# A change to a kernel

A Trainium2 kernel in raw Bass. Each change is traced through the code before it is run; then its result is given, and at the end why.

## The inputs

From the reference program:

~~~python
D_MODEL = 1024
BATCH = 1
SEQ = 256
DEPTH = 2
N_HEADS_MLA = 8
MLA_QK_NOPE = 64
MLA_QK_ROPE = 32
MLA_V = 64
MLA_Q_RANK = 768
MLA_KV_RANK = 256
MLA_QK = MLA_QK_NOPE + MLA_QK_ROPE
N_HEADS_SB = 8
SB_HEAD = 64
N_HEADS_MOBA = 8
MOBA_HEAD = 64
MOBA_BLOCK = 256
MOBA_TOPK = 3
MOBA_Q_CHUNK = 32
Q_BLOCK = 128
ROPE_THETA = 500000.0
PARTIAL_ROPE_DIM = MOBA_HEAD // 4
D_FF = 4 * D_MODEL
N_BRANCH = 3
EPS = 1e-6
NEG_INF = -1e30
W_MLA = N_HEADS_MLA * MLA_V
W_SB = N_HEADS_SB * SB_HEAD
W_MOBA = N_HEADS_MOBA * MOBA_HEAD
IN_SPLITS = (MLA_Q_RANK, MLA_KV_RANK, MLA_QK_ROPE, 3 * W_SB, 3 * W_MOBA, N_BRANCH * D_MODEL)
D_IN = sum(IN_SPLITS)
SPLIT_POINTS = [int(v) for v in np.cumsum(IN_SPLITS)[:-1]]
N_A_LAYERS = DEPTH // 2
N_B_LAYERS = DEPTH - N_A_LAYERS
N_DENSE = (DEPTH + 1) // 2
N_MOE = DEPTH // 2
ROPE_THETA_2 = 10000.0
LN_EPS = 1e-5
DN_ALPHA = (2.0 * DEPTH) ** 0.25
DN_BETA = (8.0 * DEPTH) ** -0.25
RET_HEADS = 4
RET_DK = D_MODEL // RET_HEADS
NSA_HEADS = 16
def setup_inputs(seed=0):
    out = dict(first_inputs(seed))
    for name, value in second_inputs(seed + 1).items():
        if name != "x":
            out[name + "_2"] = value
    return out
def setup_inputs(seed=0):
    import zlib
    import numpy as np
    out = dict(_drawn_inputs(seed))
    spreads = {}
    factors = {'norm1_g': 3.93,
     'q_norm_g': 8.0,
     'kv_norm_g': 8.0,
     'ret_gn_g_2': 17.796,
     'cmp_k_pe_2': 8.0,
     'cmp_k_w1_2': 2.858,
     'cmp_v_pe_2': 3.748}
    for name, (base, spread) in spreads.items():
        noise = np.random.default_rng([zlib.crc32(name.encode()), seed]).standard_normal(out[name].shape)
        drawn = base * np.exp(spread * noise) if base else spread * noise
        out[name] = __import__('jax').numpy.asarray(drawn.astype(out[name].dtype))
    for name, factor in factors.items():
        out[name] = (out[name] * factor).astype(out[name].dtype)
    return out
~~~

## The kernel

This version passes the check below. Parts that the changes do not touch are left out, as marked.

~~~python
from contextlib import ExitStack
import numpy as np
import concourse.bass as bass
from concourse import mybir
F32 = mybir.dt.float32
F32R = mybir.dt.float32r
BF16 = mybir.dt.bfloat16
I32 = mybir.dt.int32
ALU = mybir.AluOpType
ACT = mybir.ActivationFunctionType
AX = mybir.AxisListType.X
P = 128
S = 256
NT = S // P
D = 1024
DEPTH = 2
RING = 4
# ... lines 18 to 20 left out
UCOLS = 512
USIZE = UROWS * UCOLS
KB = D // P
# ... lines 24 to 31 left out
EPS, LN_EPS = 1e-6, 1e-5
NEG = -1e30
ALPHA = (2.0 * DEPTH) ** 0.25
RET_H, RET_DK, RET_DV = 4, 256, 512
RET_OUT = [(kg, n) for kg in range(6) for n in (1, 0)]
NSA_H, NSA_G = 16, 4
CMP_LEN, CMP_STRIDE, N_CMP, CMP_HID = 32, 16, 15, 256
# ... lines 39 to 44 stand in the diff
FIRST_LOADS = [m for n in (2, 0) for u in range(4) for m in (4 * n + u, 4 * n + 4 + u)]
def modulation_schedule():
    chunks, after, own = [(0, "b", i * 512, i * 512) for i in range(4)], [-2] * FIRST_MODS, [True] * FIRST_MODS
# ... lines 48 to 60 left out
MOD_CHUNKS, MOD_AFTER, MOD_OWN = modulation_schedule()
# ... lines 62 to 118 left out
class Counts:
# ... lines 120 to 122 left out
    def at(self, name, more=0):
        v = self.n.get(name, 0) + more
        for reg, stride in self.loops:
            if stride.get(name):
                v = reg * stride[name] + v
        return v
    def add(self, name, k=1):
        self.n[name] = self.n.get(name, 0) + k
# ... lines 131 to 152 left out
        unit = self.n["unit"] - 1
# ... lines 154 to 157 left out
    def parity(self, name):
        assert all(s.get(name, 0) % 2 == 0 for _, s in self.loops)
        return self.n.get(name, 0) % 2
# ... lines 161 to 168 left out
    before, loops = dict(c.n), c.loops
# ... lines 170 to 182 left out
def program(nc, a, consts, decays, out):
    ctx = ExitStack()
    with ctx:
# ... lines 186 to 203 left out
        gain_b = sb("gain_b", [P, D])
        att = sb("att", [P, 6144])
        rope_tab = sb("rope_tab", [P, NT, 2 * (16 + 8)])
        st = sb("st", [P, 160])
# ... lines 208 to 212 left out
        zero = sb("zero", [1, UCOLS], BF16)
        posi = sb("posi", [P, NT], I32)
        rounds = sb("rounds", [1, 1], I32)
        ps = ctx.enter_context(nc.psum_tensor("ps", [P, 8, 512], F32))
# ... lines 217 to 225 left out
        onehotT = [sb(f"onehotT{b}", [P, S], F32R) for b in range(2)]
        spare = sb("spare", [P, 3, USIZE])
        eh, el = (sb(f"out_{part}", [P, D], F32R)[:, :] for part in ("hi", "lo"))
        router_h, router_l = (sb(f"router_{part}", [P, KB, N_EXP], F32R)[:, :, :] for part in ("hi", "lo"))
        def k_(name):
            return const[:, CONST_AT[name][0]:CONST_AT[name][1]]
        ident = k_("ident")
# ... lines 233 to 236 left out
        unit_used = sem("unit_used")
# ... lines 238 to 240 left out
        t_ready = sem("t_ready")
        t_hi = sem("t_hi")
        t_lo = sem("t_lo")
# ... lines 244 to 248 left out
        act_ready = sem("act_ready")
# ... lines 250 to 254 left out
        comb_ready = sem("comb_ready")
        comb_free = sem("comb_free")
        gain_a_ready, gain_b_ready = sem("gain_a_ready"), sem("gain_b_ready")
        gain_a_used, gain_b_used = sem("gain_a_used"), sem("gain_b_used")
# ... lines 259 to 264 left out
        out_hi, out_lo = sem("out_hi"), sem("out_lo")
# ... lines 266 to 273 left out
        stored = sem("stored")
# ... lines 275 to 305 left out
        CW = NSA_G * N_CMP
# ... lines 307 to 315 left out
        router = mod_a[:, 512:576].rearrange("p (k n) -> p k n", k=KB)
# ... lines 317 to 322 left out
        CH = NH * N_CMP
# ... lines 324 to 327 left out
        NSA_GROUPS = [(s, kind, t, h0, n) for s in range(2) for kind in range(2) for t, h0, n in HEAD_GROUPS]
# ... lines 329 to 335 left out
        now = [route[:, 80:86], route[:, 86:92]]
# ... lines 337 to 343 left out
        def pe_program(pe, c):
# ... lines 345 to 351 left out
            def source(e):
                c.add("src")
                e.wait_ge(src_ready, c.at("src"))
            def unit(e, lhs, tiles, k0, banks, width, first, last, blocks=UROWS, at=0):
                slot, _ = c.slot()
# ... lines 357 to 373 left out
            def half_unit(e, lhs, t, ahead, k0, bank, width, first, last, blocks=UROWS, at=0):
                slot, _ = c.slot(ahead)
# ... lines 376 to 387 left out
            def by_tile(e, lhs, group, between={}, tell=False):
                for t in range(NT):
                    for i, (k0, banks, width, first, last, blocks, at) in enumerate(group):
# ... lines 391 to 397 left out
                        mm.then_inc(unit_used, 1)
# ... lines 399 to 401 left out
            def tile_turns(src, t):
                def piece(e):
                    source(e)
                    for b in range(0, KB, 4):
                        bank = 6 + c.parity("t")
                        e.wait_ge(t_lo, c.at("t", 1))
                        for j in range(4):
                            tr = e.transpose(ps[:, bank, j * P:(j + 1) * P], src(t, b + j), ident)
                        tr.then_inc(t_ready, 1)
                        c.add("t")
                return piece
            def from_turns(src, second):
                return {(0, 0): [lambda e: e.wait_ge(t_lo, c.at("t", 1))], (0, second): [turned],
# ... lines 415 to 430 left out
            def chunk(e, lhs, tiles, rows, width=UCOLS, k0=0):
                side = c.parity("chunk")
                e.wait_ge(evac_act, c.at("chunk", 1))
                e.wait_ge(evac_dve, c.at("chunk", 1))
                for i in range(units_of(rows)):
# ... lines 436 to 451 stand in the diff
                    e.wait_ge(t_lo, c.at("t", 1))
                    for j in range(2):
                        for t in range(tiles):
                            tr = e.transpose(ps[:, bank, (j * tiles + t) * P:(j * tiles + t + 1) * P],
                                             src(t, b + j), ident)
                    tr.then_inc(t_ready, 1)
                    c.add("t")
            def turned(e):
                e.wait_ge(t_lo, c.at("t", 2))
            def job(e, fill):
                side = c.parity("job")
                name, done = (("job_a", job_act), ("job_d", job_dve))[side]
                e.wait_ge(done, c.at(name, 1))
# ... lines 465 to 467 left out
            def side_job(e, fill):
                e.wait_ge(t_lo, c.at("t", 2))
# ... lines 470 to 474 left out
            def sum_modulation(e):
                n = c.n.get("mod", 0)
                e.wait_ge(t_lo, c.at("t", 2))
                e.wait_ge(job_dve, c.at("job_d", 1))
                e.wait_ge(mod_used, 4 * n + 4)
                e.matmul(ps[:, 7, :], k_("ones"), mod_sum[:, n % 2, :], start=True, stop=True).then_inc(mod_summed, 1)
                c.add("mod")
                c.add("job_d")
            def wide_turns(src, at, d, first, n=2):
                def piece(e):
                    for h in range(first, first + 2 * n, 2):
                        def fill(e, bank):
                            for j in range(2):
                                for t in range(NT):
                                    tr = e.transpose(ps[0:d, bank, (j * NT + t) * P:(j * NT + t + 1) * P],
# ... lines 490 to 514 left out
            def side_turns(g):
                def piece(e):
                    c.add("prob")
                    e.wait_ge(prob_ready, c.at("prob"))
                    for half in range(2):
                        def fill(e, bank):
                            for j in range(4):
                                at = (half * 4 + j) * P
                                tr = e.transpose(ps[:, bank, j * P:(j + 1) * P], side_p[g % 2][:, at:at + P], ident)
# ... lines 524 to 612 left out
            def own_turns(e, i):
                e.wait_ge(own_prob, i + 1)
                for half in range(2):
                    def fill(e, bank):
                        for j in range(4):
                            at = (half * 4 + j) * P
                            tr = e.transpose(ps[:, bank, j * P:(j + 1) * P], own_p[i % 2][:, at:at + P], ident)
# ... lines 620 to 775 left out
                def at(w, *pieces):
                    c.weave.setdefault(base + SIDE + w, []).extend(pieces)
# ... lines 778 to 868 left out
            def retention(e):
# ... lines 870 to 872 left out
                def at(i, *pieces):
                    c.weave.setdefault(i, []).extend(pieces)
                def wide_turn(base, b):
                    def fill(e, bank):
                        for j in range(2):
                            for t in range(NT):
                                tr = e.transpose(ps[:, bank, (j * NT + t) * P:(j * NT + t + 1) * P],
# ... lines 880 to 941 left out
            def sparse_attention(e):
                base, X = c.n.get("unit", 0), (xh, xl, P)
                def src(t, b):
                    return x[:, t, b * P:(b + 1) * P]
                def at(i, *pieces):
                    c.weave.setdefault(base + i, []).extend(pieces)
                def block_turns(w):
                    def piece(e):
# ... lines 950 to 954 left out
                        for g in range(0, NSA_G, 2):
                            def fill(e, bank):
                                for j in range(2):
                                    for t in range(NT):
                                        at = w * 512 + (g + j) * P
                                        tr = e.transpose(ps[:, bank, (j * NT + t) * P:(j * NT + t + 1) * P],
# ... lines 961 to 964 left out
                def hidden_turns(e):
                    for w in range(2):
                        def fill(e, bank):
                            for b in range(2):
                                tr = e.transpose(ps[:, bank, b * CW:(b + 1) * CW], cmp_hid[w][:, b * P:(b + 1) * P],
# ... lines 970 to 1013 left out
                source(e)
                turn(e, lambda t, b: work[:, t, b * P:(b + 1) * P], KB)
                turned(e)
# ... lines 1017 to 1026 stand in the diff
                        for part, r in ((xh, router_h), (xh, router_l), (xl, router_h)):
                            mm = e.matmul(ps[0:N_EXP, bank, 0:S], r[:, b, :], part[:, b, :],
                                          start=n == 0, stop=n == 3 * KB - 1)
                            n += 1
                    return mm
                job(e, fill)
                clear(e)
# ... lines 1034 to 1039 stand in the diff
                        e.matmul(ps[:, bank, 0:N_EXP], k_("earlier"), sel[:, t, :], start=True, stop=t == 0)
                        if t:
                            e.matmul(ps[:, bank, 0:N_EXP], k_("ones"), sel[:, 0, :], start=False, stop=True)
# ... lines 1043 to 1048 stand in the diff
                    def columns(half, part):
                        def fill(e, bank):
# ... lines 1051 to 1057 left out
                    def rows(t):
                        return lambda e: job(e, lambda e, bank: e.transpose(ps[:, bank, 0:P],
                                                                            onehot[b][:, t, :].bitcast(F32), ident))
                    return [columns(half, part) for half in range(2) for part in (xth, xtl)] + [rows(t) for t in range(NT)]
# ... lines 1062 to 1078 stand in the diff
                    before = {4 + i: [piece] for i, piece in enumerate(scatter(1 - b))}
                    before[7].append(lambda e: clear_sums(e, EXPERT))
# ... lines 1081 to 1083 left out
                    else:
# ... lines 1085 to 1088 left out
                        e.sem_inc(pe_tick, 1)
# ... lines 1090 to 1126 left out
            def first_sum(e, half, through, first):
                e.wait_ge(first_used, through)
                e.matmul(ps[:, 2 * half + 1, :], k_("ones"), mod_sum[:, half, :], start=first, stop=True).then_inc(mod_summed, 1)
# ... lines 1130 to 1146 left out
        def act_program(act, c):
            def split(e, ahead):
                slot, _ = c.slot(ahead)
# ... lines 1150 to 1157 left out
            def pass_units(e, n, pieces={}, first=0):
                for i in range(n):
                    split(e, LEAD)
                    c.add("unit")
                    for piece in c.passed():
                        piece(e)
                    for piece in pieces.get(first + i, ()):
                        piece(e)
# ... lines 1166 to 1218 left out
            def vec(e):
                c.add("vec")
                e.wait_ge(vec_ready, c.at("vec"))
# ... lines 1222 to 1378 left out
                def at(w, *pieces):
                    c.weave.setdefault(base + SIDE + w, []).extend(pieces)
# ... lines 1381 to 1460 left out
                def at(i, *pieces):
                    c.weave.setdefault(i, []).extend(pieces)
# ... lines 1463 to 1487 left out
            def sparse_attention(e):
                base = c.n.get("unit", 0)
                def at(i, *pieces):
                    c.weave.setdefault(base + i, []).extend(pieces)
                def twice_values(e):
                    e.drain()
                    e.wait_ge(evac_dve, c.at("chunk", 2))
                    for t in range(NT):
                        src = proj[:, t, 256:512].rearrange("p (g r d) -> p g r d", g=NSA_G, r=1)
                        e.activation(work[:, t, 512:1024].rearrange("p (g r d) -> p g r d", g=NSA_G, r=2),
                                     src.broadcast_to([P, NSA_G, 2, HD]), ACT.Copy).then_inc(key_ready, 1)
                def rounded(w):
                    def piece(e):
                        vec(e)
                        e.activation(flat_h[w], flat[w], ACT.Copy).then_inc(act_ready, 1)
                    return piece
                def gelu(w):
                    def piece(e):
                        e.wait_ge(unit_used, c.at("unit", RING - 1))
# ... lines 1507 to 1509 left out
                    return lambda e: jobs(e, own_head_turns(plain)[n:n + 2])
# ... lines 1511 to 1516 stand in the diff
                at(8, rounded(1))
# ... lines 1518 to 1520 left out
                at(24, heads(6))
# ... lines 1522 to 1527 stand in the diff
                        continue
                    side = c.parity("chunk")
                    c.add("chunk")
                    at_, through = NSA_COLUMNS[name], c.at("unit", RING)
                    def evacuate(e, side=side, at_=at_, through=through):
                        e.wait_ge(unit_used, through)
# ... lines 1534 to 1542 left out
            def shift_copy(w, g):
                def copy(e, bank):
                    src = ps[:, bank, :].rearrange("p (g s) -> p g s", g=2)
                    e.activation(kv_shift[w][0:HD, g:g + 2, :], src[0:HD], ACT.Copy)
                    return e.activation(kv_shift[w][HD:P, g:g + 2, 0:S - 1], src[HD:P, :, 1:S], ACT.Copy)
# ... lines 1548 to 1557 stand in the diff
                e.activation(rt[:, 0:16], rt[:, 0:16], ACT.Exp).then_inc(act_ready, 1)
                jobs(e, [plain(place[:, t, :], lambda bank: ps[:, bank, 0:16]) for t in range(NT)])
                vec(e)
# ... lines 1561 to 1567 stand in the diff
                    step(e, hidden_e[0], EXPERT, {} if last else gather_pieces(jobs, gather_jobs(plain, 1 - b)))
                    loop(e, c, D_FFE // 512 - 3, lambda e, s: step(e, hidden_e[0], EXPERT))
                    if not last:
                        step(e, hidden_e[0], EXPERT)
                    else:
# ... lines 1573 to 1578 stand in the diff
                    activate(e, EXPERT)
                    def two(e, i):
# ... lines 1581 to 1588 left out
            act.activation(c_col[:, :], st[:, 16:24], ACT.Silu).then_inc(act_ready, 1)
            vec(act)
            act.activation(st[:, 32:128], st[:, 32:128], ACT.Sin).then_inc(act_ready, 1)
# ... lines 1592 to 1595 left out
            act.activation(st[:, 8:10], st[:, 0:2], ACT.Sqrt, bias=k_("eps"), scale=1.0 / D).then_inc(act_ready, 1)
            for u in range(LEAD - 1):
                split(act, u)
            turn(act, xh, KB, by_tile=(0,))
            split(act, LEAD - 1)
            for l in range(DEPTH):
                layer(act, l)
            retention(act)
# ... lines 1604 to 1611 stand in the diff
            return {0: [of(0)], 1: [of(1)], 2: [of(2)], 3: [of(3)], 6: [of(4)], 7: [of(5)]}
        def gather_jobs(plain, b):
            out_ = []
            for half in range(2):
                for part in range(2):
# ... lines 1617 to 1634 left out
        vec_ready_last, last_root = sem("vec_ready_last"), sem("last_root")
        def dve_program(dve, c):
            def split(e, ahead):
                slot, _ = c.slot(ahead)
                src = expert_raw[c.expert_slot(ahead)[0]] if c.expert_slot(ahead) else raw[:, c.raw_slot(ahead)[0], :]
                e.wait_ge(split_hi, c.at("unit", ahead + 1))
                e.tensor_tensor(wlo[:, slot, :], src, whi[:, slot, :].bitcast(F32),
                                ALU.subtract).then_inc(split_lo, 1)
# ... lines 1643 to 1645 left out
            def add_modulation(e, m):
# ... lines 1647 to 1650 left out
                else:
                    r = RAW_OF_MOD[m]
                    w = raw[:, r % RING, :].rearrange("p (j n) -> p j n", j=UROWS)
                    e.wait_ge(raw_ready[r % RING], r // RING * 16 + 16)
# ... lines 1655 to 1664 left out
            def take_modulation(e):
                n = c.n.get("mod", 0)
                l, name, to, _ = MOD_CHUNKS[n]
# ... lines 1668 to 1672 left out
            def pass_units(e, n, pieces={}, first=0):
                for i in range(n):
                    split(e, LEAD)
                    c.add("unit")
                    for piece in c.passed():
                        piece(e)
                    for piece in pieces.get(first + i, ()):
                        piece(e)
# ... lines 1681 to 1732 left out
            def to_act(e):
                e.drain().then_inc(vec_ready, 1)
            def from_act(e):
                c.add("act")
                e.wait_ge(act_ready, c.at("act"))
            def to_pe(e):
                e.drain().then_inc(src_ready, 1)
# ... lines 1740 to 1746 left out
            def take_gain(e, which, loads=1):
                name, ready = (("ga", gain_a_ready), ("gb", gain_b_ready))[which]
                c.add(name, loads)
                e.wait_ge(ready, c.at(name) * 16)
# ... lines 1751 to 1765 left out
            def turn_first(e):
                turn(e, xh, xl, KB, by_tile=(0,))
# ... lines 1768 to 1883 left out
            def layer(e, l):
                base = c.n.get("unit", 0)
                def at(w, *pieces):
                    c.weave.setdefault(base + SIDE + w, []).extend(pieces)
# ... lines 1888 to 2016 left out
                def norm_by_tile(e, columns, scaled, normed):
# ... lines 2018 to 2028 left out
                    e.wait_ge(unit_used, c.at("unit", RING + 2))
# ... lines 2030 to 2036 left out
                def projected(t, n):
# ... lines 2038 to 2042 left out
                    if t:
                        e.sem_inc(evac_dve, 1)
                    if t and n:
                        e.sem_inc(bias_used[1], 1)
# ... lines 2047 to 2053 left out
                def from_mlp(e):
                    def columns(t, n):
# ... lines 2056 to 2059 left out
                        if t and n:
                            e.sem_inc(evac_dve, 1)
# ... lines 2062 to 2074 left out
                    if l + 1 == DEPTH:
                        e.sem_inc(gain_a_used, 1)
                    c.add("chunk")
                mlp(e, (yh, yl), D_FF, RELU2, from_mlp)
# ... lines 2079 to 2115 stand in the diff
                e.drain()
                if t and n:
                    e.sem_inc(evac_dve, 1)
                e.bn_stats(st[:, 32 + 12 * t + 6 * n:38 + 12 * t + 6 * n], x[:, t, w])
            def tile_deviation(e, t):
                e.drain()
                e.bn_aggr(st[:, 64 + 2 * t:66 + 2 * t], st[:, 32 + 12 * t:44 + 12 * t])
                e.drain()
                e.tensor_scalar(st[:, t:t + 1], st[:, 65 + 2 * t:66 + 2 * t], LN_EPS, None, ALU.add)
                to_act(e)
            def normed_tile(e, t):
                e.scalar_tensor_tensor(x[:, t, :], x[:, t, :], st[:, 64 + 2 * t:65 + 2 * t], gain_a[:, :],
                                       ALU.subtract, ALU.mult)
# ... lines 2129 to 2134 stand in the diff
                take_gain(e, 1)
                for n in range(2):
                    if n not in done:
                        tile_done(e)
                        add_columns(e, 0, n, src(0, n))
                tile_deviation(e, 0)
                normed_tile(e, 0)
                if 0 not in done:
                    e.wait_ge(unit_used, c.at("unit", RING + units // 2 - 1))
                    add_columns(e, 1, 0, src(1, 0))
                pass_units(e, 1)
                turn_first(e)
                e.wait_ge(unit_used, c.at("unit", RING + units - 2))
                add_columns(e, 1, 1, src(1, 1))
                tile_deviation(e, 1)
                if units > 2:
                    pass_units(e, 1)
                normed_tile(e, 1)
                if units > 2:
                    pass_units(e, 1)
                c.add("chunk")
                e.sem_inc(gain_a_used, 1)
                e.sem_inc(gain_b_used, 1)
# ... lines 2158 to 2172 left out
                def at(i, *pieces):
                    c.weave.setdefault(i, []).extend(pieces)
# ... lines 2175 to 2258 left out
            def sparse_attention(e):
                base = c.n.get("unit", 0)
                def at(i, *pieces):
                    c.weave.setdefault(base + i, []).extend(pieces)
# ... lines 2263 to 2335 left out
                at(33, heads(0))
# ... lines 2337 to 2342 stand in the diff
                        continue
                    side = c.parity("chunk")
                    c.add("chunk")
                    at_, through = NSA_COLUMNS[name], c.at("unit", RING)
                    def evacuate(e, side=side, at_=at_, through=through):
# ... lines 2348 to 2350 left out
                        e.wait_ge(unit_used, through)
# ... lines 2352 to 2357 left out
                to_pe(e)
                turn(e, yh, yl, KB)
                def read(e, b):
                    return e.scalar_tensor_tensor(x[:, :, 0:512], x[:, :, 0:512], ALPHA, ps[:, b:b + 2, :], ALU.mult, ALU.add)
# ... lines 2362 to 2368 stand in the diff
                n = NH * N_CMP
# ... lines 2370 to 2399 left out
            def own_attention(e):
# ... lines 2401 to 2410 left out
                def output(i):
                    s, kind, t, _, _ = NSA_GROUPS[i]
# ... lines 2413 to 2427 left out
                for i in range(NSA_STEPS + 3):
# ... lines 2429 to 2438 left out
                        jobs(e, own_prob_turns(plain, i - 1))
# ... lines 2440 to 2455 stand in the diff
                for t in range(NT):
# ... lines 2457 to 2472 left out
                for t in range(NT):
# ... lines 2474 to 2479 stand in the diff
                e.drain()
                e.tensor_reduce(rt[:, 34:36], gate, AX, ALU.add)
                e.drain()
                e.reciprocal(rt[:, 36:38], rt[:, 34:36])
# ... lines 2484 to 2488 left out
                e.tensor_reduce(rt[:, 38:39], place[:, 0, N_EXP:2 * N_EXP], AX, ALU.max)
                e.drain()
# ... lines 2491 to 2497 stand in the diff
                e.sem_inc(rounds_ready, 1)
                n_rounds = 1 if e is SILENT else e.value_load(rounds[0:1, 0:1], min_val=1, max_val=2)
                def tokens_of(e, i, b):
                    at = bass.ds(i, 1)
                    e.tensor_copy(now[b][:, 0:2].rearrange("p (t o) -> p t o", o=1), place[:, :, at])
                    e.tensor_copy(now[b][:, 2:4].rearrange("p (t o) -> p t o", o=1), sel[:, :, at])
                    e.tensor_copy(now[b][:, 4:6].rearrange("p (t o) -> p t o", o=1), gate[:, :, at])
                    e.drain()
                    for t in range(NT):
                        e.tensor_scalar(onehot[b][:, t, :], k_("iota"), now[b][:, t:t + 1], now[b][:, 2 + t:3 + t],
# ... lines 2508 to 2527 stand in the diff
                    pieces[8].append(lambda e: e.drain())
# ... lines 2529 to 2642 left out
            dve.drain().then_inc(gain_a_used, 1)
# ... lines 2644 to 2654 left out
                layer(dve, l)
            retention(dve)
# ... lines 2657 to 2665 stand in the diff
            def load(e, src):
                slot, _ = c.raw_slot()
# ... lines 2668 to 2682 left out
            def buffer_free(e, r):
# ... lines 2684 to 2686 left out
                elif before >= 0:
                    e.wait_ge(split_lo, before - sum(o < before for o in MOD_OF_RAW) + 1 + RING)
            def ada_rows(m):
                l, _, _, first = MOD_CHUNKS[m // 4]
# ... lines 2691 to 2696 left out
            def load_modulation(e, m):
                r = RAW_OF_MOD[m]
                buffer_free(e, r)
                e.dma_start(raw[:, r % RING, :].rearrange("p (j n) -> p j n", j=UROWS),
                            ada_rows(m)).then_inc(raw_ready[r % RING], 16)
            def load_expert(e, src, first=False):
                at, _ = c.expert_slot()
                e.wait_ge(split_lo, c.at("unit", 1 if first else 1 + RING - EXPERT_RING))
# ... lines 2705 to 2788 left out
            sp.dma_start(const[:, 0:NFIRST], consts[:, 0:NFIRST]).then_inc(const_ready, 16)
# ... lines 2790 to 2793 left out
            for i, m in enumerate(FIRST_LOADS):
                sp.dma_start(first_raw[m].rearrange("p (j n) -> p j n", j=UROWS), ada_rows(m)).then_inc(first_ready[m], 16)
                if i == 7:
                    sp.dma_start(x[:, :, :], a["x"].rearrange("o (t p) n -> p (o t) n", p=P)).then_inc(x_ready, 16)
            sp.wait_ge(raw_cleared, 1)
# ... lines 2799 to 2806 left out
            for name, i in NSA_UNITS:
# ... lines 2808 to 2814 left out
                load(sp, rows(w, i * UROWS * P)[:, :, first:first + width])
# ... lines 2816 to 2824 stand in the diff
            def after(e, used, name):
                c.add(name)
                e.wait_ge(used, c.at(name))
                e.sem_inc(pool_tick, 1)
            pool.memset(zero[:, :], 0.0).then_inc(zero_ready, 1)
            for s, n in ((split_lo, RING), (unit_used, RING), (evac_act, 2), (evac_dve, 2), (t_lo, 2), (job_act, 1),
                         (job_dve, 1), (comb_free, 2), (gain_a_used, 1), (gain_b_used, 1), (bias_used[1], 1), (bias_used[2], 1),
                         (mod_used, FIRST_MODS)):
                pool.sem_inc(s, n)
# ... lines 2834 to 2838 left out
            def layer(e, l):
                load_bias(e, l, 1)
                after(e, gain_b_used, "gb")
                e.dma_start(gain_b[:, 0:768], broadcast(a["q_norm_g"][l], 768)).then_inc(gain_b_ready, 16)
                e.dma_start(gain_b[:, 768:1024], broadcast(a["kv_norm_g"][l], 256)).then_inc(gain_b_ready, 16)
# ... lines 2844 to 2864 left out
            for i in range(4):
# ... lines 2866 to 2873 left out
                pool.dma_start(gain_b[:, :], broadcast(a["ln_b_2"][i // 2][i % 2], D)).then_inc(ready, 16)
# ... lines 2875 to 2882 left out
        extra_small = sem("extra_small")
        block = ctx.enter_context(nc.Block())
        @block.gpsimd
        def _(pool):
            pool_program(pool, Counts())
        @block.sync
        def _(sp):
            sp_program(sp, Counts())
        @block.tensor
        def _(pe):
            pe_program(pe, Counts())
        @block.scalar
        def _(act):
            act_program(act, Counts())
        @block.vector
        def _(dve):
# ... lines 2899 to 2917 left out
~~~

## The check

Each version is built for the chip and then run in the instruction-level simulator with its race detector on. The run must end, and the outputs must be finite and agree with the reference within bounds. A version can fail by a data race, a semaphore race, a deadlock, NaN or inf, wrong values, a read of memory that it has not written, or a refusal by the build. The simulator fills memory that was never written with NaN and refuses most reads of bytes that still belong to an earlier tile.

## Change 1, to the kernel above

~~~diff
--- before.py
+++ after.py
@@ -39,6 +39,7 @@
 D_FF2, N_EXP, D_FFE = 2816, 8, 3584
 RELU2, SWIGLU, EXPERT = (512, 4, 1, 2), (256, 4, 2, 2), (512, 8, 1, 1)
 CAP = 128
+IDLE = (14, 4, 8)
 ATT_UNITS, FF_UNITS = 88, 64
 SIDE = 24
 FIRST_MODS = 16
@@ -436,16 +437,6 @@
                     unit(e, lhs, tiles, k0 + i * UROWS, (2 * side, 2 * side + 1), width, i == 0,
                          i == units_of(rows) - 1)
                 c.add("chunk")
-            def turn_tiles(e, src, blocks):
-                for t in range(NT):
-                    source(e)
-                    for b in range(0, blocks, 4):
-                        bank = 6 + c.parity("t")
-                        e.wait_ge(t_lo, c.at("t", 1))
-                        for j in range(4):
-                            tr = e.transpose(ps[:, bank, j * P:(j + 1) * P], src(t, b + j), ident)
-                        tr.then_inc(t_ready, 1)
-                        c.add("t")
             def turn(e, src, blocks, tiles=NT):
                 for b in range(0, blocks, 2):
                     bank = 6 + c.parity("t")
@@ -1017,10 +1008,16 @@
                 chunk(e, (yh, yl, P), NT, D)
                 last_chunk(e, (yh, yl, P))
             def experts(e):
-                turn_tiles(e, lambda t, b: x[:, t, b * P:(b + 1) * P], KB)
+                def src(t, b):
+                    return x[:, t, b * P:(b + 1) * P]
+                def idle(n):
+                    for _ in range(n):
+                        e.matmul(ps[:, 5, :], zero[0:1, 0:P], zero[0:1, :], start=True, stop=True)
+                tile_turns(src, 0)(e)
+                idle(IDLE[0])
+                tile_turns(src, 1)(e)
                 turned(e)
                 clear(e)
-                source(e)
                 def fill(e, bank):
                     n = 0
                     for b in range(KB):
@@ -1034,6 +1031,7 @@
                 for t in range(NT):
                     job(e, lambda e, bank: e.transpose(ps[:, bank, 0:N_EXP], logitT[:, t * P:(t + 1) * P],
                                                        ident[0:N_EXP, 0:N_EXP]))
+                idle(IDLE[1])
                 source(e)
                 for t in range(NT):
                     def fill(e, bank):
@@ -1043,6 +1041,7 @@
                         e.matmul(ps[:, bank, N_EXP:2 * N_EXP], k_("ones"), sel[:, 0, :], start=True, stop=False)
                         return e.matmul(ps[:, bank, N_EXP:2 * N_EXP], k_("ones"), sel[:, 1, :], start=False, stop=True)
                     job(e, fill)
+                idle(IDLE[2])
                 source(e)
                 n_rounds = 1 if e is SILENT else e.value_load(rounds[0:1, 0:1], min_val=1, max_val=2)
                 def gather(b):
@@ -1062,17 +1061,17 @@
                 def scatter(b):
                     def part(t, n):
                         def piece(e):
-                            if t == 0 and n == 0:
+                            if t == 0:
                                 c.add("out")
                                 e.wait_ge(out_lo, c.at("out"))
                             e.wait_ge(comb_free, c.at("comb", 1))
                             w = slice(n * 512, (n + 1) * 512)
-                            e.matmul(ps[:, 4 + n, :], onehotT[b][:, t * P:(t + 1) * P], eh[:, w], start=True, stop=False)
-                            e.matmul(ps[:, 4 + n, :], onehotT[b][:, t * P:(t + 1) * P], el[:, w], start=False,
+                            e.matmul(ps[:, 4 + t, :], onehotT[b][:, t * P:(t + 1) * P], eh[:, w], start=True, stop=False)
+                            e.matmul(ps[:, 4 + t, :], onehotT[b][:, t * P:(t + 1) * P], el[:, w], start=False,
                                      stop=True).then_inc(comb_ready, 1)
                             c.add("comb")
                         return piece
-                    return [part(t, n) for t in range(NT) for n in range(2)]
+                    return [part(t, n) for n in range(2) for t in range(NT)]
                 def one_expert(e, b, last=False):
                     now_, next_ = (tuple(gathered[b]) + (P,), tuple(gathered[1 - b]) + (P,))
                     hid = tuple(hidden_e) + (P,)
@@ -1511,6 +1510,9 @@
                 def sigmoids(e, b):
                     e.activation(nsa_gate[:, 0, :], ps[:, b, 0:48], ACT.Sigmoid)
                     return e.activation(nsa_gate[:, 1, :], ps[:, b + 1, 0:48], ACT.Sigmoid)
+                def router_rounded(e):
+                    e.wait_ge(extra_small, 80)
+                    e.activation(router_h, router, ACT.Copy).then_inc(act_ready, 1)
                 at(4, twice_values)
                 at(6, lambda e: jobs(e, [shift_copy(1, 0), None]))
                 at(7, lambda e: jobs(e, [shift_copy(0, 0), None]))
@@ -1522,6 +1524,7 @@
                 at(33, heads(0))
                 at(36, gelu(0))
                 at(38, heads(2), lambda e: jobs(e, hidden_heads(plain)))
+                at(30, router_rounded)
                 for name, i in NSA_UNITS:
                     pass_units(e, 1, {0: [turn_second]} if name == "kv0" and i == 0 else {})
                     if name in ("v", "k") or i < 3:
@@ -1548,10 +1551,8 @@
                 return copy
             def experts(e):
                 turn_second(e)
-                vec(e)
-                e.activation(router_h, router, ACT.Copy).then_inc(act_ready, 1)
-                vec(e)
                 e.activation(xth, x[:, :, :], ACT.Copy).then_inc(act_ready, 1)
+                e.activation(st[:, 30:31], k_("eps"), ACT.Exp)
                 jobs(e, [plain(logitT, lambda bank: ps[0:N_EXP, bank, 0:S])]
                      + [plain(logit[:, t, :], lambda bank: ps[:, bank, 0:N_EXP]) for t in range(NT)])
                 vec(e)
@@ -1561,7 +1562,8 @@
                 n_rounds = 1 if e is SILENT else e.value_load(rounds[0:1, 0:1], min_val=1, max_val=2)
                 def output(e):
                     e.wait_ge(unit_used, c.at("unit", RING))
-                    e.activation(eh, ps[:, 2:4, :].rearrange("p b n -> p (b n)"), ACT.Copy).then_inc(out_hi, 1)
+                    for n in range(2):
+                        e.activation(eh[:, n * 512:(n + 1) * 512], ps[:, 2 + n, :], ACT.Copy).then_inc(out_hi, 1)
                 def one_expert(e, b, last=False):
                     output(e)
                     step(e, hidden_e[0], EXPERT)
@@ -1573,6 +1575,7 @@
                         turn(e, hidden_e[0], 4, 1)
                         pass_units(e, 4)
                 def one_round(e, r):
+                    e.activation(st[:, 30:31], k_("eps"), ACT.Silu)
                     jobs(e, gather_jobs(plain, 0))
                     pass_units(e, 8)
                     c.add("chunk")
@@ -1604,8 +1607,9 @@
             mlp(act, yh, D_FF2, SWIGLU, lambda e: layer_norm_roots(e, 2))
             sparse_attention(act)
             experts(act)
-            act.wait_ge(vec_ready_last, 1)
-            act.activation(st[:, 8:10], st[:, 0:2], ACT.Sqrt).then_inc(last_root, 1)
+            for t in range(NT):
+                act.wait_ge(vec_ready_last, t + 1)
+                act.activation(st[:, 8 + t:9 + t], st[:, t:t + 1], ACT.Sqrt).then_inc(last_root, 1)
         def gather_pieces(jobs, copies):
             def of(n):
                 return lambda e: jobs(e, copies[n:n + 1])
@@ -2079,37 +2083,34 @@
             def tile_done(e):
                 c.add("tile")
                 e.wait_ge(tile_used, c.at("tile"))
-            def inverse_deviation(e, n, final=False):
-                mv = st[:, 64:64 + 2 * n].rearrange("p (i k) -> p i k", k=2)
-                e.tensor_scalar(st[:, 0:n], mv[:, :, 1], LN_EPS, None, ALU.add)
-                if final:
-                    e.drain().then_inc(vec_ready_last, 1)
-                    e.wait_ge(last_root, 1)
-                else:
-                    to_act(e)
-                    from_act(e)
-                e.reciprocal(st[:, 16:16 + n], st[:, 8:8 + n])
-                e.drain()
             def half_moments(e, h):
                 e.drain()
                 for t in range(NT):
                     e.bn_stats(st[:, 32 + 12 * t + 6 * h:38 + 12 * t + 6 * h], x[:, t, h * 512:(h + 1) * 512])
             def last_layer_norm(e):
-                half_moments(e, 1)
-                e.drain()
                 for t in range(NT):
+                    e.drain()
+                    for h in range(2):
+                        e.bn_stats(st[:, 32 + 12 * t + 6 * h:38 + 12 * t + 6 * h], x[:, t, h * 512:(h + 1) * 512])
+                    e.drain()
                     e.bn_aggr(st[:, 64 + 2 * t:66 + 2 * t], st[:, 32 + 12 * t:44 + 12 * t])
-                e.drain()
-                inverse_deviation(e, NT, True)
+                    e.drain()
+                    e.tensor_scalar(st[:, t:t + 1], st[:, 65 + 2 * t:66 + 2 * t], LN_EPS, None, ALU.add)
+                    e.drain().then_inc(vec_ready_last, 1)
                 e.wait_ge(last_gain, 32)
                 for t in range(NT):
                     e.scalar_tensor_tensor(x[:, t, :], x[:, t, :], st[:, 64 + 2 * t:65 + 2 * t], gain_a[:, :],
                                            ALU.subtract, ALU.mult)
+                    if t == 0:
+                        for u in range(NT):
+                            e.wait_ge(last_root, u + 1)
+                            e.reciprocal(st[:, 16 + u:17 + u], st[:, 8 + u:9 + u])
                     e.drain()
-                    e.scalar_tensor_tensor(x[:, t, :], x[:, t, :], st[:, 16 + t:17 + t], gain_b[:, :], ALU.mult, ALU.add)
-                    to_pe(e)
-                e.sem_inc(gain_a_used, 1)
-                e.sem_inc(gain_b_used, 1)
+                    for h in range(2):
+                        v = x[:, t, h * 512:(h + 1) * 512]
+                        e.scalar_tensor_tensor(v, v, st[:, 16 + t:17 + t], gain_b[:, h * 512:(h + 1) * 512], ALU.mult, ALU.add)
+                        if t or h:
+                            e.drain().then_inc(x_done, 1)
             def add_columns(e, t, n, src):
                 w = slice(n * 512, (n + 1) * 512)
                 e.scalar_tensor_tensor(x[:, t, w], x[:, t, w], ALPHA, src, ALU.mult, ALU.add)
@@ -2129,6 +2130,22 @@
                 tile_inverse(e, t)
                 e.scalar_tensor_tensor(x[:, t, :], x[:, t, :], st[:, 16 + t:17 + t], gain_b[:, :], ALU.mult, ALU.add)
                 to_pe(e)
+            def layer_norm_ahead_of_experts(e, units, src):
+                pass_units(e, 1)
+                take_gain(e, 0)
+                take_gain(e, 1)
+                tile_done(e)
+                add_columns(e, 0, 1, src(0, 1))
+                tile_deviation(e, 0)
+                normed_tile(e, 0)
+                e.wait_ge(unit_used, c.at("unit", RING + units - 1))
+                add_columns(e, 1, 1, src(1, 1))
+                tile_deviation(e, 1)
+                turn_first(e)
+                normed_tile(e, 1)
+                c.add("chunk")
+                e.sem_inc(gain_a_used, 1)
+                e.sem_inc(gain_b_used, 1)
             def layer_norm_by_tile(e, units, src, done=()):
                 pass_units(e, 1)
                 take_gain(e, 0)
@@ -2337,6 +2354,10 @@
                 at(34, rope_heads_of_tiles(1024, True))
                 at(35, twice(key_twice[1], 1024))
                 at(38, heads(2), lambda e: jobs(e, [None, value_heads]))
+                def router_remainder(e):
+                    from_act(e)
+                    e.tensor_tensor(router_l, router, router_h.bitcast(F32), ALU.subtract)
+                at(31, router_remainder)
                 for name, i in NSA_UNITS:
                     pass_units(e, 1, {0: [turn_second]} if name == "kv0" and i == 0 else {})
                     if name in ("v", "k") or i < 3:
@@ -2362,7 +2383,7 @@
                 chunk(e, D, read)
                 half_moments(e, 0)
                 side = c.parity("chunk")
-                layer_norm_by_tile(e, 4, lambda t, n: ps[:, 2 * side + t, :], done=(0,))
+                layer_norm_ahead_of_experts(e, 4, lambda t, n: ps[:, 2 * side + t, :])
             def cmp_scores(e):
                 c.add("score")
                 e.wait_ge(score_ready, c.at("score"))
@@ -2440,16 +2461,13 @@
                     if i > 2 and (i - 3) % 3 != 1:
                         output(i - 3)
             def experts(e):
+                pass_units(e, 1)
                 turn_second(e)
-                e.wait_ge(extra_small, 80)
-                to_act(e)
-                from_act(e)
-                e.tensor_tensor(router_l, router, router_h.bitcast(F32), ALU.subtract)
-                e.drain()
-                to_act(e)
+                pass_units(e, 1)
                 from_act(e)
                 e.tensor_tensor(xtl, x[:, :, :], xth.bitcast(F32), ALU.subtract)
-                to_pe(e)
+                e.drain()
+                e.tensor_scalar(x[:, :, :], x[:, :, :], ALPHA, None, ALU.mult)
                 jobs(e, [plain(logitT, lambda bank: ps[0:N_EXP, bank, 0:S])]
                      + [plain(logit[:, t, :], lambda bank: ps[:, bank, 0:N_EXP]) for t in range(NT)])
                 act_copied(e)
@@ -2474,6 +2492,7 @@
                     e.tensor_scalar(rt[:, t * 8:(t + 1) * 8], logit[:, t, :], rt[:, 32 + t:33 + t], None, ALU.subtract)
                 e.drain().then_inc(src_ready, 1)
                 to_act(e)
+                pass_units(e, 1)
                 from_act(e)
                 ex = rt[:, 0:16].rearrange("p (t e) -> p t e", t=NT)
                 e.tensor_tensor(gate, ex, sel, ALU.mult)
@@ -2491,7 +2510,6 @@
                 e.tensor_scalar(rt[:, 39:40], rt[:, 38:39], float(CAP), 1.0, ALU.is_gt, ALU.add)
                 e.drain()
                 e.tensor_copy(rounds[0:1, 0:1], rt[0:1, 39:40])
-                e.tensor_scalar(x[:, :, :], x[:, :, :], ALPHA, None, ALU.mult)
                 e.drain()
                 to_pe(e)
                 to_act(e)
@@ -2508,20 +2526,21 @@
                                         ALU.is_equal, ALU.mult)
                     to_pe(e)
                 def output(e):
-                    c.add("out")
-                    e.wait_ge(out_hi, c.at("out"))
-                    e.tensor_tensor(el, ps[:, 2:4, :].rearrange("p b n -> p (b n)"), eh.bitcast(F32),
-                                    ALU.subtract).then_inc(out_lo, 1)
+                    for n in range(2):
+                        w = slice(n * 512, (n + 1) * 512)
+                        c.add("out")
+                        e.wait_ge(out_hi, c.at("out"))
+                        e.tensor_tensor(el[:, w], ps[:, 2 + n, :], eh[:, w].bitcast(F32), ALU.subtract).then_inc(out_lo, 1)
                 def add_output(b):
                     def part(t, n):
                         def piece(e):
                             c.add("comb")
                             e.wait_ge(comb_ready, c.at("comb"))
                             w = slice(n * 512, (n + 1) * 512)
-                            e.scalar_tensor_tensor(x[:, t, w], ps[:, 4 + n, :], now[b][:, 4 + t:5 + t], x[:, t, w],
+                            e.scalar_tensor_tensor(x[:, t, w], ps[:, 4 + t, :], now[b][:, 4 + t:5 + t], x[:, t, w],
                                                    ALU.mult, ALU.add).then_inc(comb_free, 1)
                         return piece
-                    return [part(t, n) for t in range(NT) for n in range(2)]
+                    return [part(t, n) for n in range(2) for t in range(NT)]
                 def one_expert(e, i, b, last=False):
                     output(e)
                     pieces = {5 + n: [piece] for n, piece in enumerate(add_output(1 - b))}
@@ -2657,9 +2676,7 @@
             mlp(dve, (yh, yl), D_FF2, SWIGLU, lambda e: layer_norm_by_tile(e, 2, mlp_sum))
             sparse_attention(dve)
             experts(dve)
-            half_moments(dve, 0)
             last_layer_norm(dve)
-            dve.sem_inc(x_done, 1)
         extra_used, rounds_ready = sem("extra_used"), sem("rounds_ready")
         last_gain, x_done = sem("last_gain"), sem("x_done")
         def sp_program(sp, c):
@@ -2816,9 +2833,13 @@
             for n in range(2):
                 columns(sp, a["nsa_w_out_2"][0], D, n * 512)
             experts(sp)
+            rows_out = out.rearrange("o (t p) n -> p (o t) n", p=P)
             sp.wait_ge(x_done, 1)
-            sp.dma_start(out.rearrange("o (t p) n -> p (o t) n", p=P), x[:, :, :]).then_inc(stored, 16)
-            sp.wait_ge(stored, 16)
+            sp.dma_start(rows_out[:, 0, :], x[:, 0, :]).then_inc(stored, 16)
+            for h in range(2):
+                sp.wait_ge(x_done, 2 + h)
+                sp.dma_start(rows_out[:, 1, h * 512:(h + 1) * 512], x[:, 1, h * 512:(h + 1) * 512]).then_inc(stored, 16)
+            sp.wait_ge(stored, 48)
         def pool_program(pool, c):
             def broadcast(v, n):
                 return v.rearrange("(o n) -> o n", o=1).broadcast_to([P, n])
~~~

### Trace

1. The hunks in order.
 - `IDLE = (14, 4, 8)` is a new constant.
 - PE: `turn_tiles` goes. `experts` uses `tile_turns(src, t)`, dummy matmuls into bank 5, and one `source(e)` fewer.
 - PE `scatter`: bank `4 + t` in place of `4 + n`, n outer, one `out_lo` wait per n.
 - ACT: `router_rounded` at weave 30, two `vec` waits removed, scratch activations into `st[:, 30:31]`, `eh` written by halves, the last root taken per tile.
 - DVE: `inverse_deviation` goes, `last_layer_norm` works by tile, `layer_norm_ahead_of_experts` is new, `router_remainder` sits at 31, unit passes move into `experts`, ALPHA scaling moves up, `output` and `add_output` are reordered.
 - SP: three stores on `x_done` 1, 2, 3 and `stored` 48.

2. Source counts on PE. Before: two in `turn_tiles`, then one `source(e)` ahead of the router matmul. Now each `tile_turns` opens with `source(e)`, and the third is gone. On DVE the `to_pe(e)` after `xtl` is gone too, so 3 against 3 becomes 2 against 2. Does the router matmul lose an ordering? It reads `xh`, `xl`, `router_h` and `router_l`. The first two are covered by `turned(e)`. The router parts are written at weaves 30 and 31; DVE takes `from_act` before reading `router_h`, and the later `to_pe` of `normed_tile` drains DVE, so the second `source` covers both. Closed.

3. Act and vec counts. ACT loses two `vec(e)`; DVE loses two `to_act(e)`. The router's `act_ready` moves from `experts` to weave 30 and its `from_act` to weave 31. Could another `act_ready` fall between and let DVE through early? Visible ACT increments near there are `rounded(1)` at 8 and `gelu(0)` at 36, and printed DVE pieces stand at 33, 34, 35 and 38. ACT lines 1518 to 1520 and earlier DVE weaves are left out; the printed ones show no crossing. The read of `router` has its own `e.wait_ge(extra_small, 80)`, and DVE inherits it through `act_ready`. Whether the pool issues those loads before waiting for a later gain is in left-out lines.

4. `xth` now reads x with no `vec`. DVE finishes tile 1 and calls `to_pe`, PE waits in `source`, transposes and raises `t_ready`, and ACT's `turn_second` consumes that. Order is transitive. Then DVE waits `from_act`, writes `xtl`, drains and scales x by ALPHA. Is anyone still reading unscaled x? PE's transposes completed before `turn_second` could copy them; ACT's read completed at `act_ready`; the gather uses `xth` and `xtl`. PE's sight of `xtl` comes from the later `to_pe` before selection. Closed.

5. Dummy matmuls: `e.matmul(ps[:, 5, :], zero[0:1, 0:P], zero[0:1, :], start=True, stop=True)`. K=1, M=128, N=512, bf16 into one fp32 bank: legal by the Trainium skill's PSUM page (one matmul output within a 2 KiB bank). `zero` is memset by the pool with `zero_ready`. Does anything live sit in bank 5? Transposes use 6 and 7. `sum_modulation` takes bank 7 while counting `job_d`, so the jobs appear to use 6 and 7; the job's bank line is left out. The chunk sums read at the end are `ps[:, 2 * side + t, :]`, banks 0 to 3. Expert outputs are banks 2 and 3, scatter 4 and 5. Scatter comes later on the same in-order PE and begins with `start=True`, so zeros are overwritten. An earlier attention read of bank 5 by ACT or DVE must precede `yh`, the chunk and the two `source` waits. No collision appears.

6. New norm order. After `pass_units(e, 1)` DVE waits `c.at("unit", RING + units - 1)`. With base B that is B+1+4+3 = B+8; the old wait, after two passes, was B+2+4+2 = B+8. Question: can PE use all four units when DVE has split one fewer? `tile_done` for tile 0 stood after a single pass in the old body too, and the `by_tile` loop takes all units of the group for t=0 before t=1. All four units are then already split at one pass. No deadlock there.

7. Remaining passes: one at the top of `experts`, one after `turn_second`, one after the softmax `to_act`; 1+3 = 4 as before. They come later than before. Does the delay starve ACT? A raw buffer is reloaded after the `split_lo` of the unit a ring earlier. DVE has split through B+LEAD, so raw units through B+LEAD+4 may load, past the B+LEAD+3 ACT needs for four passes. `load_expert` uses `1` if `first`, else `1 + RING - EXPERT_RING`, whose constant is left out; a ring of four or more gives at least the same margin. ACT passes no units in `experts` before `one_round`, so `split_hi` for DVE's late passes is already raised.

8. `tile_deviation(e, 1)` now comes before `turn_first`. ACT's order of root 0, tile 0 copies, root 1 can proceed: tile 0's two groups of transposes go to banks 6 and 7, free by the outstanding `t_lo`. DVE then runs `turn_first`, giving PE `t_lo` for tile 1, then `normed_tile(e, 1)` gives `src_ready`. `add_columns` still raises `evac_dve` at t=1, n=1. Moments for h=0 come from `half_moments(e, 0)`. Closed.

9. Output halves. ACT raises `out_hi` after bank 2, then after bank 3. DVE waits 1, then 2, and raises `out_lo` each time; the engines touch one bank only in succession. Scatter parts are (t0,n0), (t1,n0), (t0,n1), (t1,n1) on banks 4, 5, 4, 5; the third waits for `out_lo` 2. `comb_free` starts at 2, so each reuse of a bank waits for the read two earlier, and DVE's list has the same order. `clear_sums` follows the fourth part in `before[7]`, after both halves were read. ACT's next `eh` write waits `unit_used` at all earlier units; in-order matmuls put the scatter before that. Closed.

10. Last norm. For each t: drain, two `bn_stats`, drain, `bn_aggr`, drain, add eps, drain with `vec_ready_last`. ACT waits 1 then 2 and writes `st[:, 8]` and `st[:, 9]`. DVE waits `last_root` 1 and 2 before the reciprocals, and `e.drain()` comes before `st[:, 16 + t]` is used as a scalar. `x_done` rises at (0,1), (1,0), (1,1): 1, 2, 3. SP stores tile 0, then each half of tile 1, disjoint bytes; 3 × 16 = 48. Closed.

11. Scratch `st[:, 30:31]`: the moments use 32 to 55, means 64 to 67, inverses 16 and 17, roots 8 and 9. No overlap is printed. Removed names `turn_tiles` and `inverse_deviation` show no surviving caller in the printed lines; `half_moments` keeps its definition. The dropped final `gain_a_used`, `gain_b_used` and `to_pe` would matter only to a later waiter, and none is printed.

12. Weighing. No certain fault is found. The riskiest new access is ACT's read of x for `xth` without `vec`, closed by `source(e)` in `tile_turns` followed by `t_ready`. Second is the later passing of units, closed by `tile_done` after one pass. What remains rests on left-out lines: the place of the router load in the pool's order and the weave neighbours of 30 and 31. A pass is forecast.

Verdict before the run: it passes the check (chance of passing: 80 in 100).

### Result

The version passed the check.

## Why change 1 passed

A near version failed with a data race:

~~~text
PsumBankConflict: PSUM bank conflict (core 0): DVE READ(ps) and the earlier PE WRITE(ps) both use PSUM bank 4, partitions 0-31, and nothing orders them: the earlier instruction is PE instruction #7873 and engine DVE is only synchronized with PE instructions through #7865.
Prior Instruction I-11208 :  PE Matmult out=[dt.float32@ps_set+2048:[[4096, 128], [1, 512]]] in=[dt.float32r@out_lo_set:[[1024, 128], [1, 512]], dt.float32r@onehotT1_set+128:[[256, 128], [1, 128]]] start_tensor_calc=False stop_tensor_calc=True tile_size=(128, 128) tile_position=(0, 0)  update:S[comb_ready]++1
[cut]
~~~

From that version to this one:

~~~diff
--- before.py
+++ after.py
@@ -1067,6 +1067,6 @@
                             e.wait_ge(comb_free, c.at("comb", 1))
                             w = slice(n * 512, (n + 1) * 512)
-                            e.matmul(ps[:, 4 + n, :], onehotT[b][:, t * P:(t + 1) * P], eh[:, w], start=True, stop=False)
-                            e.matmul(ps[:, 4 + n, :], onehotT[b][:, t * P:(t + 1) * P], el[:, w], start=False,
+                            e.matmul(ps[:, 4 + t, :], onehotT[b][:, t * P:(t + 1) * P], eh[:, w], start=True, stop=False)
+                            e.matmul(ps[:, 4 + t, :], onehotT[b][:, t * P:(t + 1) * P], el[:, w], start=False,
                                      stop=True).then_inc(comb_ready, 1)
                             c.add("comb")
@@ -2084,15 +2084,4 @@
                 c.add("tile")
                 e.wait_ge(tile_used, c.at("tile"))
-            def inverse_deviation(e, n, final=False):
-                mv = st[:, 64:64 + 2 * n].rearrange("p (i k) -> p i k", k=2)
-                e.tensor_scalar(st[:, 0:n], mv[:, :, 1], LN_EPS, None, ALU.add)
-                if final:
-                    e.drain().then_inc(vec_ready_last, 1)
-                    e.wait_ge(last_root, 1)
-                else:
-                    to_act(e)
-                    from_act(e)
-                e.reciprocal(st[:, 16:16 + n], st[:, 8:8 + n])
-                e.drain()
             def half_moments(e, h):
                 e.drain()
@@ -2549,5 +2538,5 @@
                             e.wait_ge(comb_ready, c.at("comb"))
                             w = slice(n * 512, (n + 1) * 512)
-                            e.scalar_tensor_tensor(x[:, t, w], ps[:, 4 + n, :], now[b][:, 4 + t:5 + t], x[:, t, w],
+                            e.scalar_tensor_tensor(x[:, t, w], ps[:, 4 + t, :], now[b][:, 4 + t:5 + t], x[:, t, w],
                                                    ALU.mult, ALU.add).then_inc(comb_free, 1)
                         return piece
~~~

The fragile place is the scatter into banks 4 and 5. The code's rule: the pool gives `comb_free` a start of 2, so PE may run two parts ahead of DVE, and consecutive parts must use different banks. Here the order is `for n in range(2) for t in range(NT)` and the target `ps[:, 4 + t, :]`: banks 4, 5, 4, 5. The third part needs `comb_free` 3, that is, DVE's first read done.

The near version had the same order but wrote `ps[:, 4 + n, :]`: banks 4, 4, 5, 5. The second part needed only the second initial credit and could write bank 4 while DVE was still to read the first. The message fits: the write at `ps_set+2048` is bank 4 (2048 / 512), `onehotT1_set+128` is tile 1, `out_lo_set` at offset 0 is half 0, so the pair is (t=1, n=0). DVE was synchronized only through #7865, short of #7873. That the DVE read is the (t=0, n=0) one is likely, since its instruction is not printed.

The kernel before the change also used `4 + n`, safe because its order was t outer, n inner, giving 4, 5, 4, 5. The PSUM page forbids two engines in one bank and quadrant at once, so the message and the skill agree.

The trace in hindsight. The forecast was right. Step 9 decided it: banks 4, 5, 4, 5 against a `comb_free` start of 2, with DVE reading in the same order. Step 5 is loose, not false, where it leans on "the two `source` waits": the first 14 idle matmuls follow only one, since `idle(IDLE[0])` stands between the two `tile_turns`. Step 12 ranked the `xth` read as riskiest and left out the bank order. Step 3 called an increment of `gelu(0)` visible, though the lines of `gelu` that could raise `act_ready` are left out. Step 3 also rested on left-out pool loads and weave pieces, step 5 on the unprinted job banks, step 7 on the unprinted `EXPERT_RING`, and step 8 on ACT's unprinted order. The pass settles these doubts for the simulator; a chip run is not run.

To carry over. When a loop over parts that share PSUM banks through a counted credit is reordered, list the bank of each part in the new order and check that no bank returns after fewer parts than there are initial credits.
